# A change to a kernel

A Trainium2 kernel in raw Bass. Each change is traced through the code before it is run; then its result is given, and at the end why.

## The inputs

From the reference program:

~~~python
D_MODEL = 1024
BATCH = 1
SEQ = 128
DEPTH = 1
DEC_BATCH = 1
DEC_SEQ = 256
PAST_LEN = 128
GRID_W = 64
POOL_WIDTH = 512
POOL_GROUPS = 4
POOL_GROUP_DIM = POOL_WIDTH // POOL_GROUPS
POOL_WINDOWS = (2, 4, 8, 16)
MLSTM_HEADS = 4
MLSTM_HEAD_DIM = 128
MLSTM_WIDTH = MLSTM_HEADS * MLSTM_HEAD_DIM
MIX_WIDTH = POOL_WIDTH + MLSTM_WIDTH
N_DIR = 2
GATE_COLS = N_DIR * 2 * MLSTM_HEADS
IN_COLS = POOL_WIDTH + 4 * MLSTM_WIDTH + GATE_COLS
CHUNK = 64
N_EXPERTS = 64
TOP_K = 6
N_EXPERT_GROUPS = 8
TOPK_GROUPS = 4
EXPERT_DIM = 256
SHARED_DIM = 256
ROUTED_SCALE = 2.5
N_MOD = 6
EPS = 1e-6
kernel_name = "hybrid_pool_mlstm_moe_flow_step"
_drawn_inputs = setup_inputs
def setup_inputs(seed: int = 0) -> dict:
    key = jax.random.key(seed)
    ks = jax.random.split(key, 26)
    D = D_MODEL
    H, Dh = MLSTM_HEADS, MLSTM_HEAD_DIM
    def nrm(k, shape, s):
        return jax.random.normal(k, shape, jnp.float32) * s
    def gain(k):
        return 1.0 + nrm(k, (DEPTH, D), 0.05)
    b_i = nrm(ks[0], (DEPTH, N_DIR, 1, H), 0.1)
    b_f = 3.0 + 3.0 * jax.random.uniform(ks[1], (DEPTH, N_DIR, 1, H), jnp.float32)
    return {
        "x_prompt": nrm(ks[2], (BATCH, SEQ, D), 1.0),
        "x_sample": nrm(ks[3], (DEC_BATCH, DEC_SEQ, D), 1.0),
        "state_C": nrm(ks[4], (DEC_BATCH, DEPTH, N_DIR, H, Dh, Dh), 0.3),
        "state_n": nrm(ks[5], (DEC_BATCH, DEPTH, N_DIR, H, Dh), 0.3),
        "state_m": nrm(ks[6], (DEC_BATCH, DEPTH, N_DIR, H), 1.0),
        "c": nrm(ks[7], (DEC_BATCH, D), 1.0),
        "c_ctx": nrm(ks[8], (D,), 1.0),
        "w_ada": nrm(ks[9], (DEPTH, D, N_MOD * D), 0.5 * D ** -0.5),
        "b_ada": nrm(ks[10], (DEPTH, N_MOD * D), 0.1),
        "g_pre_mix": gain(ks[11]),
        "w_in": nrm(ks[12], (DEPTH, D, IN_COLS), D ** -0.5),
        "b_gate": jnp.concatenate([b_i, b_f], axis=2),
        "w_pool": nrm(ks[13], (DEPTH, POOL_GROUPS, POOL_GROUP_DIM, POOL_GROUP_DIM), POOL_GROUP_DIM ** -0.5),
        "pool_scale": 1.0 + nrm(ks[14], (DEPTH, POOL_WIDTH), 0.1),
        "w_out": nrm(ks[15], (DEPTH, MIX_WIDTH, D), MIX_WIDTH ** -0.5),
        "g_post_mix": gain(ks[16]),
        "g_pre_ffn": gain(ks[17]),
        "w_router": nrm(ks[18], (DEPTH, D, N_EXPERTS), D ** -0.5),
        "b_router": nrm(ks[19], (DEPTH, N_EXPERTS), 0.01),
        "w_expert_gu": nrm(ks[20], (DEPTH, N_EXPERTS, D, 2 * EXPERT_DIM), D ** -0.5),
        "w_expert_down": nrm(ks[21], (DEPTH, N_EXPERTS, EXPERT_DIM, D), EXPERT_DIM ** -0.5),
        "w_shared_gu": nrm(ks[22], (DEPTH, D, 2 * SHARED_DIM), D ** -0.5),
        "w_shared_down": nrm(ks[23], (DEPTH, SHARED_DIM, D), SHARED_DIM ** -0.5),
        "g_post_ffn": gain(ks[24]),
    }
def setup_inputs(seed=0):
    import zlib
    import numpy as np
    out = dict(_drawn_inputs(seed))
    spreads = {}
    factors = {'g_post_ffn': 4.048}
    for name, (base, spread) in spreads.items():
        noise = np.random.default_rng([zlib.crc32(name.encode()), seed]).standard_normal(out[name].shape)
        drawn = base * np.exp(spread * noise) if base else spread * noise
        out[name] = __import__('jax').numpy.asarray(drawn.astype(out[name].dtype))
    for name, factor in factors.items():
        out[name] = (out[name] * factor).astype(out[name].dtype)
    return out
~~~

## The kernel

This version passes the check below. Parts that the changes do not touch are left out, as marked.

~~~python
from contextlib import ExitStack
import numpy as np
import concourse.bass as bass
from concourse import mybir
P = 128
D = 1024
NC = D // P
T_CTX, T_LAT = 128, 256
T = T_CTX + T_LAT
NT = T // P
GRID_W = 64
WINDOWS = (2, 4, 8, 16)
H = 4
# ... lines 14 to 29 left out
FIXED = 4
TRIPLES = 6
# ... lines 32 to 43 left out
def plan():
    three = list(range(FIXED, FIXED + TRIPLES))
# ... lines 46 to 52 left out
    for _, name in where:
        if name == "3+1":
            groups.append([(three.pop(0), 3), (one.pop(0), 1)])
# ... lines 56 to 59 left out
    assert not three and not two and not one and len(groups) == FIXED // 2 + total
    out = []
    for g in groups:
        first, made = 0, []
        for r, n in g:
            assert n == blocks_of(r)
            made.append((r, first, n))
            first += n
        assert first == 4
# ... lines 69 to 104 left out
def box(n, w):
    m = np.zeros((n, n))
    for t in range(n):
        lo, hi = max(t - w // 2, 0), min(t + w - w // 2, n)
        m[t, lo:hi] = 1.0 / (hi - lo)
    return m
def pool_constants():
    c = np.zeros((P, len(WINDOWS), T_CTX + 2 * T_LAT), np.float32)
    for g, w in enumerate(WINDOWS):
        c[:, g, 0:T_CTX] = (box(T_CTX, w) - np.eye(T_CTX)).T
        lat = (np.kron(box(T_LAT // GRID_W, w), box(GRID_W, w)) - np.eye(T_LAT)).T
        c[:, g, T_CTX:] = lat.reshape(2, P, T_LAT).transpose(1, 0, 2).reshape(P, 2 * T_LAT)
    return c.reshape(P, -1)
class Chain:
    def __init__(self, engine, semaphore, count=0):
        self.engine, self.semaphore, self.count = engine, semaphore, count
    def add(self, instruction):
        instruction.then_inc(self.semaphore, 1)
        self.count = self.count + 1
    def wait(self):
        self.engine.wait_ge(self.semaphore, self.count)
    def link(self, instruction):
        self.add(instruction)
        self.wait()
def build_layer(nc, t_in, t_out):
    with ExitStack() as ctx:
        cursor = [(nc.sbuf_base + 31) // 32 * 32]
        def at(name, shape, offset, dt=F32):
            return nc.alloc_sbuf_tensor_at(name, shape, dt, offset=offset)
# ... lines 134 to 143 left out
        def sem(name):
            return ctx.enter_context(nc.semaphore(name))
# ... lines 146 to 152 left out
        tT_lo = at("tT_lo", [P, NC, T], cursor[0], F32R)
        hT_at = cursor[0]
        hT = place("hT", [P, NC, T])
        w_hi = [at(f"w_hi{k}", [P, NC // 2, MW], tail[k], F32R) for k in range(2)]
        tT_hi = [at(f"tT_hi{k}", [P, NC // 2, T], tail[2 + k], F32R) for k in range(2)]
# ... lines 158 to 166 left out
        BC = region(24576)
        Z = region(49152)
# ... lines 169 to 176 left out
        xn = at("xn", [P, NT, D], BC)
        g_in = at("g_in", [36, T], BC)
        g_lf = at("g_lf", [36, T], BC + 1536)
        g_t = at("g_t", [36, T], BC + 3072)
        g_b = at("g_b", [36, T], BC + 4608)
        g_u = at("g_u", [36, T], BC + 6144)
        g_mx = at("g_mx", [36, T], BC + 7680)
# ... lines 184 to 191 stand in the diff
        w_pool = at("w_pool", [P, len(WINDOWS), P], BC + 21248)
        g_nat = at("g_nat", [36, 3, T], BC + 15104)
        bc = at("bc", [P, 6, D], BC)
        hgT = at("hgT", [P, NC, P], BC)
        y_hi = at("y_hi", [P, D], BC + 4096, F32R)
        y_lo = at("y_lo", [P, D], BC + 8192, F32R)
        sil = at("sil", [P, F], BC + 12288)
        act = at("act", [P, 2, P], BC + 13312)
        actT = at("actT", [P, 2, P], BC + 14336)
        onehot = [at("onehot0", [P, NT, P], BC + 15360, F32R), at("onehot1", [P, NT, P], BC + 16896, F32R)]
        onehotT = [at("onehotT0", [P, NT, P], BC + 18432, F32R), at("onehotT1", [P, NT, P], Z + 24576, F32R)]
        posm = at("posm", [P, NT, NE], BC + 19968)
        comb = at("comb", [P, NT, NE], BC + 20736)
        comb2 = at("comb2", [P, NT, NE, 2], BC + 21984, F32R)
        wsl = at("wsl", [P, 2], BC + 21536)
        rank0 = at("rank0", [P, N_OVER + 2], BC + 21568)
# ... lines 208 to 214 left out
        poolm = at("poolm", [P, len(WINDOWS), T_CTX + 2 * T_LAT], Z + 32832)
# ... lines 216 to 218 left out
        modT = at("modT", [P, 2, NC, 2], Z + 47584)
# ... lines 220 to 263 left out
        psum = ctx.enter_context(nc.psum_tensor("psum", [P, 8 * 512], F32))
        def bank(b, a=0, z=512):
            return psum[:, 512 * b + a:512 * b + z]
        x_in, ct_in, const_in = sem("x_in"), sem("ct_in"), sem("const_in")
        rows_in, gate_in, pool_in = sem("rows_in"), sem("gate_in"), sem("pool_in")
# ... lines 269 to 276 left out
        mod_ready, modT_done, modT_ready = sem("mod_ready"), sem("modT_done"), sem("modT_ready")
        mod_a_ready, h1_act, h1_dve = sem("mod_a_ready"), sem("h1_act"), sem("h1_dve")
        wgp_ready, gates_done, z_done, z_act, z_dve = (
            sem("wgp_ready"), sem("gates_done"), sem("z_done"), sem("z_act"), sem("z_dve"))
        abs_ready, soft_ready, scans_ready, w_ready, nat_ready = (
            sem("abs_ready"), sem("soft_ready"), sem("scans_ready"), sem("w_ready"), sem("nat_ready"))
        gT_done, gT_ready, em_ready, ktok_done, ktok_ready = (
            sem("gT_done"), sem("gT_ready"), sem("em_ready"), sem("ktok_done"), sem("ktok_ready"))
        w_hi_ready, w_lo_ready, half_used = sem("w_hi_ready"), sem("w_lo_ready"), sem("half_used")
        th_ready, tl_ready, mhi_ready = sem("th_ready"), sem("tl_ready"), sem("mhi_ready")
# ... lines 287 to 315 left out
        def rows_to_dram(engine, m, first, end, semaphore):
            engine.dma_start(mod_dram[m, first:end, :].rearrange("i (j x) -> j i x", j=4), modrow[m:m + 97:32, first:end, :])\
                .then_inc(semaphore, 16)
        def row_from_dram(engine, dst, m, first, semaphore):
            engine.dma_start(dst, mod_dram[m:m + 1, first:first + 2, :].rearrange("m i x -> m (i x)").broadcast_to([P, D]))\
                .then_inc(semaphore, 16)
        w_ada = t_in["w_ada"][0].rearrange("(p c) n -> p c n", c=NC)
        w_in = t_in["w_in"][0].rearrange("(c p) n -> p c n", p=P)
        w_out = t_in["w_out"][0].rearrange("(c p) n -> p c n", p=P)
        w_sgu = t_in["w_shared_gu"][0].rearrange("(p c) n -> p c n", c=NC)
        w_sdn = t_in["w_shared_down"][0].rearrange("(p j) n -> p j n", j=2)
# ... lines 327 to 333 stand in the diff
        assert len(order) % SLOTS == 0 and chunk["s"] % SLOTS == SLOTS - 1
        def chunk_source(name):
            if name[0] == "a" and name != "a":
                i = int(name[1:])
                return w_ada[:, :, 512 * i:512 * (i + 1)]
# ... lines 339 to 346 left out
        z_units = ([("q", i) for i in range(H)] + [("k", i) for i in range(H)] + [("v", i) for i in range(NT)]
                   + [("o", i) for i in range(NT)] + [("u", i) for i in range(NT)])
        by_act = [n for n, (w, _) in enumerate(z_units) if w in "qko"]
        by_dve = [n for n, (w, _) in enumerate(z_units) if w in "vu"]
        ends = {n: w for n, (w, _) in enumerate(z_units) if n + 1 == len(z_units) or z_units[n + 1][0] != w}
        def wait_chunk(engine, name):
            engine.wait_ge(gu_used[chunk[name] % SLOTS], chunk[name] // SLOTS + 1)
        def wait_unit(engine, n):
            if n in ends:
                wait_chunk(engine, ends[n])
# ... lines 357 to 367 stand in the diff
                if half == 0:
                    engine.wait_ge(half_used, k // 2)
                else:
                    wait_chunk(engine, w)
        def low(engine, k):
            w, half = SPLIT[k]
            s = chunk[w] % SLOTS
            cs = slice(4 * half, 4 * half + 4)
            engine.wait_ge(w_hi_ready, k + 1)
            engine.tensor_tensor(w_lo[s][:, cs, :], w_gu[s][:, cs, :], w_hi[half][:, :, :].bitcast(F32), ALU.subtract)\
                .then_inc(w_lo_ready, 1)
        def three(t, out, lhs, rhs, start, stop):
            t.matmul(out, lhs[0], rhs[0], start=start, stop=False)
            t.matmul(out, lhs[0], rhs[1], start=False, stop=False)
            return t.matmul(out, lhs[1], rhs[0], start=False, stop=stop)
        SH_BANK = [0, 2, 4]
        STEPS = 8
        def natural(d, tile):
            if d == 0:
                return slice(P * tile, P * tile + P)
            first = T_CTX - 1 if tile == 0 else T - 1 - P * (tile - 1)
            last = first - P
            return slice(first, last if last >= 0 else None, -1)
# ... lines 391 to 420 left out
        def _(sp):
# ... lines 422 to 424 left out
            for i, name in enumerate(order):
# ... lines 426 to 485 left out
        def _(a):
            own = Chain(a, act_own)
            a.wait_ge(zeroed, 1)
            for m, name in enumerate(("c_ctx", "c")):
# ... lines 490 to 495 left out
            for i in range(NT):
                own.link(a.activation(hT[:, 0:4, 0:D // 4], x[:, i, :].rearrange("p (a b) -> p a b", a=4), ACT.Square,
                                      accum_out=sum_sq[:, i:i + 1]))
            a.activation(sum_sq, sum_sq, ACT.Sqrt, bias=eps, scale=1.0 / D).then_inc(sq_ready, 1)
            def high(k):
                w, half = SPLIT[k]
                i = chunk[w]
                a.wait_ge(gu_in[i % SLOTS], 16 * (i // SLOTS + 1))
# ... lines 504 to 519 stand in the diff
            a.dma_start(c0n[:, :, 0:DH], t_in["state_C"][0, 0].rearrange("d h k v -> k (d h) v")).then_inc(state_in, 16)
            with nc.allow_non_contiguous_dma(reason="a few hundred single values"):
                a.dma_start(pool_scale, t_in["pool_scale"][0].rearrange("(g e) -> e g", e=P)).then_inc(pool_in, 16)
                a.dma_start(c0n[:, :, DH:DV].rearrange("p r o -> p (r o)"),
                            t_in["state_n"][0, 0].rearrange("d h k -> k (d h)")).then_inc(state_in, 16)
            a.dma_start(w_router[:, :, :], t_in["w_router"][0].rearrange("(p c) n -> p c n", c=NC)).then_inc(router_in, 16)
            a.dma_start(b_router[:, :], t_in["b_router"][0:1, :].broadcast_to([P, NE])).then_inc(router_in, 16)
            def z_evac(n):
                w, i = z_units[n]
                wait_unit(a, n)
                if w == "q":
                    a.activation(qT[:, i, :], bank(z_bank(n), 0, T), ACT.Copy).then_inc(z_act, 1)
                elif w == "k":
# ... lines 533 to 555 stand in the diff
                    .then_inc(grow2_in, 16)
            high(6)
            high(7)
            a.wait_ge(gT_ready, 1)
            a.activation(emT[:, :, :], gT[:, 1, :, :], ACT.Exp, scale=-1.0).then_inc(em_ready, 1)
            high(8)
            for n in range(11, 14):
                z_evac(n)
            high(9)
            high(10)
            high(11)
            a.wait_ge(ktok_done, 1)
            a.activation(k_tok[:, :], bank(0), ACT.Copy).then_inc(ktok_ready, 1)
            a.wait_ge(pool_in, 48)
            def pool_out(g):
                a.wait_ge(yp_done, g + 1)
                a.activation(hT[:, g, :], bank(4 + g % 2, 0, T), ACT.Copy, scale=pool_scale[:, g:g + 1])\
                    .then_inc(yp_ready, 1)
            for g in range(4):
# ... lines 575 to 577 left out
                a.activation(dT[g % 2][:, :], bank(2 + g % 2, 0, T), ACT.Copy).then_inc(dT_ready, 1)
# ... lines 579 to 585 left out
            a.activation(tT_hi[0][:, :, :], hT[:, 0:4, :], ACT.Copy).then_inc(th_ready, 1)
            def numerators(n):
# ... lines 588 to 592 left out
                for i in range(1, NT):
                    a.activation(nd[n % 2][:, i, :], bank(7, DV * (i - 1), DV * i), ACT.Copy,
                                 scale=gT[:, 2, i, row:row + 1]).then_inc(nd_ready, 1)
                a.activation(c0n[:, row, :], bank(7, 2 * DV, 3 * DV), ACT.Copy).then_inc(c_ready, 1)
            def exponentials(n):
# ... lines 598 to 601 left out
                a.activation(kw[n % 2][:, :], k_tok[:, DH * h:DH * (h + 1)], ACT.Copy,
                             scale=gT[:, 2, 0, row:row + 1]).then_inc(kw_ready, 1)
# ... lines 604 to 606 left out
                for b, (ks, qs) in enumerate(blocks(d)):
                    src = em[d][:, qs, :] if ks == qs else bank(4 + d, P * qs, P * qs + P)
                    ins = a.activation(e_t[n % 2][:, b, :], src, ACT.Exp, bias=gT[:, 0, ks, row:row + 1])
# ... lines 610 to 625 left out
            for m in range(2):
                for k, first in enumerate((4, 8, 6)):
                    row_from_dram(a, bc[:, 3 * m + k, :], m, first, bc_in[m])
            for i in range(NT):
                a.wait_ge(mT_done, i + 1)
                a.activation(tT_hi[1][:, :, P * i:P * i + P], bank(6 + i % 2).rearrange("p (h t) -> p h t", h=H), ACT.Copy)\
                    .then_inc(mhi_ready, 1)
            def norm_mix(i):
# ... lines 634 to 638 left out
                a.activation(sum_sq[:, i:i + 1], sum_sq[:, i:i + 1], ACT.Sqrt, bias=eps, scale=1.0 / D)\
                    .then_inc(msq, 1)
            def norm_x1(i):
                a.wait_ge(x1_ready, i + 1)
                own.link(a.activation(junk[:, :], x[:, i, :], ACT.Square, accum_out=sum_sq2[:, i:i + 1]))
                a.activation(sum_sq2[:, i:i + 1], sum_sq2[:, i:i + 1], ACT.Sqrt, bias=eps, scale=1.0 / D)\
                    .then_inc(xsq, 1)
            def high_part(i):
                a.wait_ge(hp_ready, i + 1)
                a.activation(h_hi[:, i, :], hp[:, :], ACT.Copy).then_inc(hi_ready, 1)
            def h2T_evac(i):
                for half in range(2):
                    a.wait_ge(h2T_done, 2 * i + half + 1)
                    a.activation(hT[:, 4 * half:4 * half + 4, P * i:P * i + P],
                                 bank(2 * i + half).rearrange("p (c t) -> p c t", c=4), ACT.Copy).then_inc(h2T_ready, 1)
# ... lines 654 to 661 left out
            high(12)
            high(13)
# ... lines 664 to 679 left out
            def actT_evac(count):
                a.wait_ge(aT_done, count)
                a.activation(actT[:, :, :], bank(7, 0, F).rearrange("p (j s) -> p j s", j=2), ACT.Copy)\
# ... lines 683 to 687 left out
            def hg_evac(p):
                for n in range(2):
                    a.wait_ge(gathered, p * 2 + (n + 1))
                    a.activation(hg[:, 512 * n:512 * n + 512], bank(n), ACT.Copy).then_inc(hg_ready, 1)
            def hgT_evac(p):
                for n in range(2):
                    a.wait_ge(hgT_done, p * 2 + (n + 1))
                    a.activation(hgT[:, 4 * n:4 * n + 4, :].rearrange("p c s -> p (c s)"), bank(n), ACT.Copy)\
                        .then_inc(hgT_ready, 1)
            def group(p, s_last, loads):
# ... lines 698 to 704 left out
                a.activation(y_hi[:, :], bank(3, 0, 1024), ACT.Copy).then_inc(yhi_ready, 1)
# ... lines 706 to 728 left out
            for i in range(NT):
# ... lines 730 to 732 left out
                a.activation(sum_sq[:, i:i + 1], sum_sq[:, i:i + 1], ACT.Sqrt, bias=eps, scale=1.0 / D)\
                    .then_inc(fsq, 1)
        @block.vector
        def _(v):
            own = Chain(v, dve_own)
            own.add(v.memset(scT[:, :, :], 0.0))
            own.add(v.memset(small[:, :], 0.0))
            own.wait()
# ... lines 741 to 747 stand in the diff
            own.link(v.reciprocal(rstd, sum_sq))
            for i in range(NT):
                v.tensor_scalar(xn[:, i, :], x[:, i, :], rstd[:, i:i + 1], None, ALU.mult).then_inc(xn_ready, 1)
# ... lines 751 to 772 stand in the diff
            for c in range(NC // 2):
# ... lines 774 to 787 stand in the diff
                    ins = v.tensor_scalar(dst[32:36, P * tile:P * tile + P],
                                          bank(0, 0, T)[64 * b + 32:64 * b + 36, natural(1, tile)],
                                          b_gate[32:36, b:b + 1], None, ALU.add)
                    own.add(ins)
            own.wait()
            v.scalar_tensor_tensor(g_t[:, :], g_lf[:, :], -1.0, g_lf[:, :], ALU.mult, ALU.max).then_inc(abs_ready, 1)
            own.link(v.tensor_scalar(g_lf[:, :], g_lf[:, :], 0.0, None, ALU.min))
            v.wait_ge(soft_ready, 1)
            own.link(v.tensor_tensor(g_lf[:, :], g_lf[:, :], g_t[:, :], ALU.subtract))
            SEG = ((0, T_CTX), (T_CTX, T))
            for lo, hi in SEG:
                own.add(v.tensor_tensor_scan(g_b[:, lo:hi], g_lf[:, lo:hi], g_lf[:, lo:hi], 0.0, ALU.add, ALU.bypass))
            own.wait()
            own.link(v.tensor_tensor(g_u[:, :], g_in[:, :], g_b[:, :], ALU.subtract))
            for (lo, hi), init in zip(SEG, (0.0, m0)):
                own.add(v.tensor_tensor_scan(g_mx[:, lo:hi], g_u[:, lo:hi], g_u[:, lo:hi], init, ALU.max, ALU.max))
            own.wait()
            own.add(v.tensor_scalar(g_lf[:, :], g_mx[:, :], -1.0, None, ALU.mult))
            own.wait()
            v.tensor_tensor(g_b[:, :], g_b[:, :], g_mx[:, :], ALU.add).then_inc(scans_ready, 1)
            v.wait_ge(scans_ready, 1)
            v.wait_ge(w_ready, 2)
            for n, rows in enumerate((g_u, g_b, g_t)):
# ... lines 811 to 817 stand in the diff
                v.tensor_copy(v1[:, z_units[n][1], :, 0:DH], bank(z_bank(n)).rearrange("p (h e) -> p h e", h=H))\
# ... lines 819 to 825 stand in the diff
            one_plus(8, 2).then_inc(mods_final, 1)
            for n in range(14, 17):
                wait_unit(v, n)
                v.tensor_copy(u_tok[:, z_units[n][1], :], bank(z_bank(n))).then_inc(z_dve, 1)
            def outputs(n):
# ... lines 831 to 840 left out
                own.link(v.scalar_tensor_tensor(den, raw, -1.0, raw, ALU.mult, ALU.max))
                own.link(v.tensor_tensor(den, den, emT[:, :, row:row + 1].rearrange("p i o -> p (i o)"), ALU.max))
                own.link(v.reciprocal(rden, den))
                for i in range(NT):
                    dst = hsum[:, i, DH * h:DH * (h + 1)]
                    if d == 0:
                        ins = v.tensor_scalar(dst, t[:, i, 0:DH], rden[:, i:i + 1], None, ALU.mult)
                    else:
                        ins = v.scalar_tensor_tensor(dst, t[:, i, 0:DH], rden[:, i:i + 1], dst, ALU.mult, ALU.add)
# ... lines 850 to 862 left out
            def probabilities(n):
# ... lines 864 to 871 left out
                own.add(v.tensor_tensor(p_t[n % 2][:, 0:cut, :], e_t[n % 2][:, 0:cut, :],
                                        bank(sa, 0, P * cut).rearrange("p (b t) -> p b t", b=cut), ALU.mult))
                v.tensor_tensor(p_t[n % 2][:, cut:4, :], e_t[n % 2][:, cut:4, :],
                                rest.rearrange("p (b t) -> p b t", b=4 - cut), ALU.mult).then_inc(p_ready, 1)
# ... lines 876 to 885 left out
            for i in range(NT):
                v.tensor_tensor(hsum[:, i, :], hsum[:, i, :], o_tok[:, i, :], ALU.mult).then_inc(yml_ready, 1)
            for i in range(NT):
                v.wait_ge(mhi_ready, i + 1)
                v.tensor_tensor(tT_lo[:, 4:8, P * i:P * i + P], bank(6 + i % 2).rearrange("p (h t) -> p h t", h=H),
                                tT_hi[1][:, :, P * i:P * i + P].bitcast(F32), ALU.subtract).then_inc(mT_ready, 1)
            def bcast(k, i):
                return bc[:, k + 3 * (i > 0), :]
            def mix_normed(i):
# ... lines 895 to 899 left out
                v.scalar_tensor_tensor(tn[:, :], bank(2 * i, 0, 1024), rstd[:, i:i + 1], bcast(0, i), ALU.mult, ALU.mult)\
                    .then_inc(tn_ready, 1)
            def modulated(i):
# ... lines 903 to 908 left out
                own.link(v.scalar_tensor_tensor(hp[:, :], x[:, i, :], rstd2[:, i:i + 1], bcast(1, i), ALU.mult, ALU.mult))
# ... lines 910 to 913 left out
            def low_part(i):
                v.wait_ge(hi_ready, i + 1)
                v.tensor_tensor(h_lo[:, i, :], hp[:, :], h_hi[:, i, :].bitcast(F32), ALU.subtract)\
# ... lines 917 to 932 left out
            def sh_a(i):
# ... lines 934 to 936 left out
                v.tensor_tensor(act[:, :, :].rearrange("s j q -> s q j"), sil[:, :].rearrange("s (q j) -> s q j", j=2),
                                bank(SH_BANK[i], F, 2 * F).rearrange("s (q j) -> s q j", j=2), ALU.mult)\
# ... lines 939 to 961 left out
            own.link(v.tensor_scalar(gext[:, :, 0:NG], gsel, BIG, NEG, ALU.mult, ALU.add))
            for i in range(NT):
                own.add(v.tensor_tensor(ext[:, i, 0:NE].rearrange("p (g e) -> p g e", g=NG),
                                        biased[:, i, :].rearrange("p (g e) -> p g e", g=NG),
                                        gsel[:, i, :].unsqueeze(2).broadcast_to([P, NG, NE // NG]), ALU.mult))
# ... lines 967 to 992 left out
            v.tensor_tensor(modrow[:, 10:12, :], modrow[:, 10:12, :], grow[:, 0, :, :], ALU.mult).then_inc(grow2_ready, 1)
            own.link(v.tensor_tensor(comb[:, :, :], s_prob[:, :, :], emask[:, :, :], ALU.mult))
            own.link(v.tensor_reduce(wsum, comb[:, :, :], AX.X, ALU.add))
            own.link(v.reciprocal(wsum, wsum))
            for i in range(NT):
                own.add(v.tensor_scalar(comb[:, i, :], comb[:, i, :], wsum[:, i:i + 1], ROUTED_SCALE, ALU.mult, ALU.mult))
            own.wait()
            own.link(v.tensor_copy(comb2[:, :, :, 0], comb[:, :, :]))
            own.link(v.tensor_tensor(comb2[:, :, :, 1], comb[:, :, :], comb2[:, :, :, 0].bitcast(F32), ALU.subtract))
            v.wait_ge(pos_done, 1)
            ranks = bank(3, 0, NT * NE).rearrange("p (i e) -> p i e", i=NT)
            own.link(v.scalar_tensor_tensor(posm[:, :, :], ranks, 1.0, emask[:, :, :], ALU.add, ALU.mult))
            own.link(v.tensor_scalar(posm[:, :, :], posm[:, :, :], -1.0, None, ALU.add))
            counts = bank(3, NT * NE, NT * NE + NE)
            own.link(v.scalar_tensor_tensor(key[:, :], counts, float(NE), const[:, C_KEY:C_END], ALU.mult, ALU.add))
            own.link(v.tensor_tensor(own_key[:, :], key[0:NE, :], ident[0:NE, 0:NE], ALU.mult))
            own.link(v.tensor_reduce(items[0:NE, 0:1], own_key[:, :], AX.X, ALU.add))
            v.tensor_scalar(beaten[:, :], key[0:NE, :], items[0:NE, 0:1], None, ALU.is_lt).then_inc(beaten_ready, 1)
            def slots_of(e, par, column, first, width, after=None):
                own.add(v.tensor_copy(ident_w[:, :, P + 2 * column:P + 2 * column + 2],
                                      comb2[:, :, bass.ds(e, 1), :].rearrange("p i o w -> p i (o w)")))
                for i in range(NT):
                    dst = onehot[par][:, i, first:first + width]
# ... lines 1016 to 1022 left out
            def make_onehot(k):
                for column, (r, first, n) in enumerate(PLAN[k]):
                    e = r if r < FIXED else v.value_load(table_e[0:1, r:r + 1], min_val=0, max_val=NE - 1)
                    ins = slots_of(e, k % 2, column, BLOCK * first, BLOCK * n)
# ... lines 1027 to 1037 left out
            def onehot_T(p, par, parts):
# ... lines 1039 to 1041 left out
                for column, (first, end) in enumerate(parts):
                    q = slice(first, end)
# ... lines 1044 to 1055 left out
            own.link(v.scalar_tensor_tensor(ranked[:, :], ranks_of[0:NE, :], const[0:NE, C_INDEX:C_INDEX + 1],
                                            experts[0:NE, :], ALU.is_equal, ALU.mult))
            own.link(v.tensor_reduce(items[0:NE, 1:2], ranked[:, :], AX.X, ALU.add))
            v.tensor_scalar(diag_s[:, :], ident[0:NE, 0:NE], items[0:NE, 1:2], None, ALU.mult).then_inc(order_item_ready, 1)
# ... lines 1060 to 1063 left out
            own.link(v.tensor_scalar(alloc[:, :], ranks_of, float(FIRST_SINGLE), -float(BLOCK), ALU.is_ge, ALU.mult))
            own.link(v.tensor_scalar(part[:, :], ranks_of, float(FIXED + TRIPLES), float(BLOCK), ALU.is_lt, ALU.mult))
            own.link(v.tensor_tensor(alloc[:, :], alloc[:, :], part[:, :], ALU.add))
            own.link(v.tensor_scalar(part[:, :], ranks_of, float(FIXED), -float(BLOCK), ALU.is_lt, ALU.mult))
            own.link(v.scalar_tensor_tensor(alloc[:, :], alloc[:, :], float(CAP), part[:, :], ALU.add, ALU.add))
            own.link(v.tensor_tensor(part[:, :], counts, alloc[:, :], ALU.subtract))
# ... lines 1070 to 1076 left out
            own.link(v.scalar_tensor_tensor(mt, ix, const[:, C_RANK:C_RANK + 1], fl, ALU.is_equal, ALU.mult))
            own.link(v.tensor_tensor(match2[:, :, :], match[:, :, :],
                                     experts.unsqueeze(1).broadcast_to([P, ROUNDS, NE]), ALU.mult))
# ... lines 1080 to 1082 left out
            own.link(v.tensor_tensor(match2[:, :, :], match2[:, :, :], match[:, :, :], ALU.mult))
            own.link(v.tensor_reduce(items[:, 1:2], match2[:, :, :].rearrange("p r e -> p (r e)"), AX.X, ALU.add))
            own.link(v.tensor_scalar(items[:, 1:2], items[:, 1:2], FAR, None, ALU.add))
            own.add(v.tensor_scalar(diag_e[:, :], ident[:, 0:N_OVER + 2], items[:, 0:1], None, ALU.mult))
            v.tensor_scalar(diag_r[:, :], ident[:, 0:N_OVER + 2], items[:, 1:2], None, ALU.mult).then_inc(item_ready, 1)
            f_first(2)
            def group_output(p, par):
# ... lines 1090 to 1092 left out
                v.scalar_tensor_tensor(act[:, :, :].rearrange("s j q -> s q j"), sil[:, :].rearrange("s (q j) -> s q j", j=2),
                                       wsl[:, par:par + 1], bank(2, F, 2 * F).rearrange("s (q j) -> s q j", j=2),
                                       ALU.mult, ALU.mult).then_inc(a_ready, 1)
                f_add(p)
            def low_y(p):
                v.wait_ge(yhi_ready, p + 1)
                v.wait_ge(y_ready, p + 1)
                v.tensor_tensor(y_lo[:, :], bank(3, 0, 1024), y_hi[:, :].bitcast(F32), ALU.subtract).then_inc(y_ready, 1)
# ... lines 1101 to 1112 left out
            def over_count():
                own.link(v.tensor_scalar(match[0:1, 0, 0:OVER_PAIRS], const[0:1, C_IOTA:C_IOTA + OVER_PAIRS], 2.0,
                                         index[0:1, ROUNDS - 1, NE - 1:NE], ALU.mult, ALU.is_lt))
# ... lines 1116 to 1118 left out
                own.link(v.tensor_tensor(items[0:1, 3:4], items[0:1, 3:4], items[0:1, 4:5], ALU.subtract))
# ... lines 1120 to 1164 left out
            def gated(i):
                v.wait_ge(fsq, i + 1)
                own.link(v.tensor_tensor(hg[:, :], bank(2 * i, 0, 1024),
                                         gate_rows[:, min(i, 1), :], ALU.mult))
            def result(i):
                own.link(v.reciprocal(rstd[:, i:i + 1], sum_sq[:, i:i + 1]))
                v.scalar_tensor_tensor(x[:, i, :], hg[:, :], rstd[:, i:i + 1], x[:, i, :],
                                       ALU.mult, ALU.add)\
# ... lines 1173 to 1178 left out
        def _(g):
            g.wait_ge(zeroed, 2)
            ada_rows = t_in["b_ada"][0].rearrange("(i j x) -> j i x", i=12, j=4)
            for m in range(2):
                g.dma_start(modrow[m:m + 97:32, :, :], ada_rows).then_inc(rows_in, 16)
                for n, name in enumerate(("g_pre_mix", "g_post_mix", "g_pre_ffn")):
                    g.dma_start(grow[m:m + 97:32, n, :, :], t_in[name][0].rearrange("(i j x) -> j i x", i=2, j=4))\
                        .then_inc(rows_in, 16)
            g.dma_start(wgs[:, :, :], w_in[:, :, 5 * MW:5 * MW + 16]).then_inc(gate_in, 16)
            with nc.allow_non_contiguous_dma(reason="a few single gate and state values"):
                for d in range(2):
                    g.dma_start(b_gate[32 * d:32 * d + H, :], t_in["b_gate"][0, d].rearrange("g h -> h g"))\
# ... lines 1191 to 1200 stand in the diff
            g.wait_ge(hp_ready, NT)
            g.memset(y_hi[:, :].bitcast(F32), 0.0).then_inc(zeroed, 1)
            g.memset(y_lo[:, :].bitcast(F32), 0.0).then_inc(zeroed, 1)
            g.wait_ge(mods_final, 2)
            for i in range(NT):
# ... lines 1206 to 1218 left out
        def _(t):
            def ada(i):
                n = chunk[f"a{i}"]
                s = n % SLOTS
                if i == 0:
                    t.wait_ge(sc_ready, 1)
                t.wait_ge(gu_in[s], 16 * (n // SLOTS + 1))
# ... lines 1226 to 1231 stand in the diff
                                       scT[:, c, :], w_gu[s][:, c, P * j:P * j + P],
                                       start=(c == 0), stop=(c == NC - 1), tile_position=(0, 32 * j))
                ins.then_inc(gu_used[s], 1)
            ada(0)
            ada(1)
            t.wait_ge(const_in, 16)
            for i in range(NT):
                t.wait_ge(xn_ready, i + 1)
                for c in range(NC):
                    ins = t.transpose(psum[:, T * c + P * i:T * c + P * i + P], xn[:, i, P * c:P * c + P], ident)
            ada(2)
            ada(3)
            t.wait_ge(mod_a_ready, 1)
            for i in range(4):
# ... lines 1246 to 1265 stand in the diff
                        if half == 0 and prior is not None:
                            if prior in by_act:
                                t.wait_ge(z_act, by_act.index(prior) + 1)
                            else:
# ... lines 1270 to 1275 stand in the diff
                                            (tT_hi[half][:, j, :], tT_lo[:, c, :]), c == 0, c == NC - 1)
                            else:
                                cols = slice(P * i, P * (i + 1))
                                ins = three(t, bank(z_bank(n)), (tT_hi[half][:, j, cols], tT_lo[:, c, cols]),
                                            (w_hi[half][:, j, :], w_lo[s][:, c, :]), c == 0, c == NC - 1)
                        if half:
                            ins.then_inc(gu_used[s] if n in ends else z_done, 1)
                    if half == 0:
                        ins.then_inc(half_used, 1)
# ... lines 1285 to 1295 stand in the diff
                    for a_ in range(3):
                        for tile in range(NT):
                            col = T + 24 * a_ + 8 * tile
                            ins = t.matmul(bank(1, col, col + 2 * H), g_nat[:, a_, P * tile:P * tile + P],
# ... lines 1300 to 1307 stand in the diff
                ins = t.transpose(bank(0, DH * h, DH * (h + 1)), kT[:, h, 0:P], ident)
            ins.then_inc(ktok_done, 1)
            t.wait_ge(pool_in, 48)
            t.wait_ge(z_act, 11)
            t.wait_ge(z_dve, 6)
            def differences(g):
                if g >= 2:
                    t.wait_ge(dT_ready, g - 1)
                cols = slice(P * g, P * g + P)
                b = bank(2 + g % 2, 0, T)
                t.matmul(b[:, 0:T_CTX], u_tok[:, 0, cols], poolm[:, g, 0:T_CTX], start=True, stop=True)
                for k in range(2):
                    ins = t.matmul(b[:, T_CTX:T], u_tok[:, 1 + k, cols],
                                   poolm[:, g, T_CTX + T_LAT * k:T_CTX + T_LAT * (k + 1)], start=(k == 0), stop=(k == 1))
# ... lines 1322 to 1342 left out
            def minus_maxima(n):
# ... lines 1344 to 1346 left out
                q = slice(32 * d, 32 * d + H)
# ... lines 1348 to 1362 left out
            def wo_step(n, half, i):
                s = chunk[f"w{n}"] % SLOTS
                for j in range(4):
                    c = 4 * half + j
                    cols = slice(P * i, P * (i + 1))
                    ins = three(t, bank(2 * i + n), (tT_hi[half][:, j, cols], tT_lo[:, c, cols]),
                                (w_hi[half][:, j, :], w_lo[s][:, c, :]), c == 0, c == NC - 1)
                if half == 0 and i == NT - 1:
                    ins.then_inc(half_used, 1)
                elif half == 1 and i == NT - 1:
                    ins.then_inc(gu_used[s], 1)
# ... lines 1374 to 1380 stand in the diff
            for i in range(NT):
                t.wait_ge(yml_ready, i + 1)
                if i == 0:
                    t.wait_ge(unit_ready, 2 * H)
                    t.wait_ge(c_ready, 2 * H)
# ... lines 1386 to 1391 left out
            for step in range(3 * NT):
# ... lines 1393 to 1395 left out
                if i == 0:
                    t.wait_ge(w_lo_ready, SPLIT.index((f"w{n}", half)) + 1)
# ... lines 1398 to 1405 left out
            def sh_gu(i):
                t.wait_ge(gu_in[s_sh], 16 * PRE)
                for c in range(NC):
                    if c % 4 == 0:
                        t.wait_ge(h2T_ready, 2 * i + c // 4 + 1)
                    ins = t.matmul(bank(SH_BANK[i]), hT[:, c, P * i:P * i + P], w_gu[s_sh][:, c, :],
# ... lines 1412 to 1429 left out
            ada(10)
            ada(11)
# ... lines 1432 to 1439 left out
            for i in range(NT):
                for c in range(NC):
                    ins = t.matmul(bank(6, NE * i, NE * (i + 1)), hT[:, c, P * i:P * i + P], w_router[:, c, :],
# ... lines 1443 to 1491 left out
            def tiles_of(group_slots, width):
                made = []
                for s, first, end in group_slots:
                    for col in range(first, end, width):
                        made.append((s, slice(col, col + width), col + width == end))
# ... lines 1497 to 1609 left out
_OUTS = [(1, T_CTX, D), (1, T_LAT, D), (1, 1, 2, H, DH, DH), (1, 1, 2, H, DH), (1, 1, 2, H)]
def kernel(**inputs):
# ... lines 1612 to 1621 left out
    t_out = [nc.dram_tensor(f"out_{i}", shape, F32, kind="ExternalOutput").ap() for i, shape in enumerate(_OUTS)]
# ... lines 1623 to 1625 left out
~~~

## The check

Each version is built for the chip and then run in the instruction-level simulator with its race detector on. The run must end, and the outputs must be finite and agree with the reference within bounds. A version can fail by a data race, a semaphore race, a deadlock, NaN or inf, wrong values, a read of memory that it has not written, or a refusal by the build. The simulator fills memory that was never written with NaN and refuses most reads of bytes that still belong to an earlier tile. The race detector takes semaphore waits and drains, with what follows from them, as order. Queue order serves between TensorE's matmuls and transposes, except in the row-tile case below; on another engine it does not order a compute instruction's write after an earlier compute instruction's read, whatever the distance. It also counts as data races, when nothing orders them, two engines on one PSUM bank and 32-partition quadrant, reads included; two matmuls from different row tiles of one tiling mode into one bank and quadrant; and two Pool instructions in which different Q7 cores both read or both write the same 16 partitions, the cores being counted from each operand's start partition. A wait on an engine's compute instruction covers its earlier compute instructions. Most reads of SBUF or PSUM bytes last written under another tensor's name are refused, padding included.

## Change 1, to the kernel above

~~~diff
--- before.py
+++ after.py
@@ -184,8 +184,9 @@
         em = [at("em0", [P, NT, P], BC), at("em1", [P, NT, P], BC + 9280)]
         nd = [at("nd0", [P, NT, DV], BC + 6144), at("nd1", [P, NT, DV], BC + 7712)]
         kw = [at("kw0", [P, DH], BC + 10816), at("kw1", [P, DH], BC + 11328)]
-        wgp = at("wgp", [P, NC, 100], BC + 12288)
-        wgs = at("wgs", [P, NC, 16], BC + 15488)
+        wg_hi = at("wg_hi", [P, NC, P], BC + 12288, F32R)
+        wg_lo = at("wg_lo", [P, NC, P], BC + 16384, F32R)
+        wgs = at("wgs", [P, NC, 16], BC + 20480)
         e_t = [at("e0", [P, 4, P], BC + 15104), at("e1", [P, 4, P], BC + 17152)]
         p_t = [at("p0", [P, 4, P], BC + 19200), at("p1", [P, 4, P], BC + 21248)]
         dT = [at("dT0", [P, T], BC + 15104), at("dT1", [P, T], BC + 17152)]
@@ -327,7 +328,7 @@
         w_egu = t_in["w_expert_gu"][0].rearrange("e (p c) n -> e p c n", c=NC)
         w_edn = t_in["w_expert_down"][0].rearrange("e (p j) n -> e p j n", j=2)
         COL = {"u": 0, "q": MW, "k": 2 * MW, "v": 3 * MW, "o": 4 * MW}
-        order = ["a0", "a1", "a2", "a3", "q", "a4", "a5", "k", "a6", "a7", "v", "a8", "a9", "o", "u",
+        order = ["a0", "a1", "a2", "a3", "q", "a4", "a5", "k", "v", "a6", "a7", "o", "u", "a8", "a9",
                  "w0", "w1", "a10", "a11", "s"]
         chunk = {name: i for i, name in enumerate(order)}
         PRE = len(order) // SLOTS
@@ -357,11 +358,13 @@
             else:
                 engine.wait_ge(z_done, n + 1 - sum(m < n for m in ends))
         def z_bank(n):
-            return 2 + z_units[n][1]
+            w, i = z_units[n]
+            return (1, 2, 6, 7)[i] if w == "q" else 2 + i
         def before(n):
-            same = [m for m in range(n) if z_units[m][1] == z_units[n][1]]
+            same = [m for m in range(n) if z_bank(m) == z_bank(n)]
             return same[-1] if same else None
         SPLIT = [(w, half) for w in ("q", "k", "v", "o", "u", "w0", "w1") for half in range(2)]
+        PARTS = ((0, 2), (2, 4), (4, 8))
         def half_free(engine, k):
             if k >= 2:
                 w, half = SPLIT[k - 2]
@@ -504,16 +507,19 @@
                 half_free(a, k)
                 a.activation(w_hi[half][:, :, :], w_gu[i % SLOTS][:, 4 * half:4 * half + 4, :], ACT.Copy)\
                     .then_inc(w_hi_ready, 1)
+            high(0)
             a.wait_ge(modT_ready, 1)
             for c in range(NC // 2, NC):
                 for m, (lo, hi) in enumerate(((0, T_CTX), (T_CTX, T))):
                     a.activation(hT[:, c, lo:hi], psum[:, T * c + lo:T * c + hi], ACT.Identity,
                                  bias=modT[:, 0, c, m:m + 1], scale=modT[:, 1, c, m:m + 1]).then_inc(h1_act, 1)
-            high(0)
-            a.wait_ge(h1_dve, NC)
-            a.activation(tT_hi[0][:, :, :], hT[:, 0:4, :], ACT.Copy).then_inc(th_ready, 1)
-            a.wait_ge(h1_act, NC)
-            a.activation(tT_hi[1][:, :, :], hT[:, 4:8, :], ACT.Copy).then_inc(th_ready, 1)
+            for first, end in PARTS:
+                if first < 4:
+                    a.wait_ge(h1_dve, 2 * end)
+                else:
+                    a.wait_ge(h1_act, NC)
+                a.activation(tT_hi[first // 4][:, first % 4:end - 4 * (first // 4), :], hT[:, first:end, :], ACT.Copy)\
+                    .then_inc(th_ready, 1)
             high(1)
             a.dma_start(poolm[:, :, :].rearrange("p g n -> p (g n)"), t_in["pool_constants"]).then_inc(pool_in, 16)
             a.dma_start(w_pool[:, :, :], t_in["w_pool"][0].rearrange("g c e -> c g e")).then_inc(pool_in, 16)
@@ -533,23 +539,23 @@
                     a.activation(kT[:, i, :], bank(z_bank(n), 0, T), ACT.Copy, scale=DH ** -0.5).then_inc(z_act, 1)
                 else:
                     a.activation(o_tok[:, i, :], bank(z_bank(n)), ACT.Sigmoid).then_inc(z_act, 1)
-            a.wait_ge(abs_ready, 1)
-            own.link(a.activation(g_t[:, :], g_t[:, :], ACT.Exp, scale=-1.0))
-            a.activation(g_t[:, :], g_t[:, :], ACT.Ln, bias=1.0).then_inc(soft_ready, 1)
             high(2)
             for n in range(4):
                 z_evac(n)
             high(3)
+            a.wait_ge(abs_ready, 1)
+            own.link(a.activation(g_t[:, :], g_t[:, :], ACT.Exp, scale=-1.0))
+            a.activation(g_t[:, :], g_t[:, :], ACT.Ln, bias=1.0).then_inc(soft_ready, 1)
+            high(4)
+            for n in range(4, 8):
+                z_evac(n)
+            high(5)
             a.wait_ge(scans_ready, 1)
             a.activation(g_t[:, 0:T_CTX], g_u[:, 0:T_CTX], ACT.Exp, bias=g_lf[:, T_CTX - 1:T_CTX]).then_inc(w_ready, 1)
             a.activation(g_t[:, T_CTX:T], g_lf[:, T_CTX:T], ACT.Exp, bias=m0).then_inc(w_ready, 1)
             for d in range(2):
                 a.dma_start(t_out[4][0, 0, d].rearrange("(h o) -> h o", o=1),
                             g_b[32 * d:32 * d + H, T_CTX - 1:T_CTX]).then_inc(m_out, 16)
-            high(4)
-            for n in range(4, 8):
-                z_evac(n)
-            high(5)
             a.wait_ge(mod_a_ready, 1)
             for m in range(2):
                 a.dma_start(grow[m:m + 97:32, 0, :, :], t_in["g_post_ffn"][0].rearrange("(i j x) -> j i x", i=2, j=4))\
@@ -741,7 +747,8 @@
             v.memset(eps, EPS).then_inc(zeroed, 1)
             own.add(v.memset(modrow[:, :, :], 0.0))
             v.memset(grow[:, :, :, :], 0.0).then_inc(zeroed, 1)
-            own.add(v.memset(wgp[:, :, :], 0.0))
+            own.add(v.memset(wg_hi[:, :, :].bitcast(F32), 0.0))
+            own.add(v.memset(wg_lo[:, :, :].bitcast(F32), 0.0))
             own.add(v.memset(v1[:, :, :, DH:DV], 1.0))
             own.wait()
             v.wait_ge(sq_ready, 1)
@@ -751,22 +758,25 @@
             def ada_evac(i):
                 if i == 0:
                     v.wait_ge(rows_in, 16 * 8)
-                wait_chunk(v, f"a{max(i, 3)}")
+                wait_chunk(v, f"a{max(i, 2 + i % 2)}")
                 b = 6 + i % 2
                 v.tensor_tensor(modrow[:, i, :], bank(b, P * (i % 4), P * (i % 4) + P), modrow[:, i, :], ALU.add)\
                     .then_inc(mod_ready, 1)
             def one_plus(i, g):
                 return v.scalar_tensor_tensor(modrow[:, i:i + 2, :], modrow[:, i:i + 2, :], 1.0, grow[:, g, :, :],
                                               ALU.add, ALU.mult)
-            for i in range(4):
+            v.wait_ge(gate_in, 16 * 5)
+            for d in range(2):
+                for g in range(2):
+                    here = slice(64 * g + 32 * d, 64 * g + 32 * d + H)
+                    there = slice(8 * d + 4 * g, 8 * d + 4 * g + H)
+                    own.link(v.tensor_copy(wg_hi[:, :, here], wgs[:, :, there]))
+                    v.tensor_tensor(wg_lo[:, :, here], wgs[:, :, there], wg_hi[:, :, here].bitcast(F32), ALU.subtract)\
+                        .then_inc(wgp_ready, 1)
+            for i in (0, 2, 1, 3):
                 ada_evac(i)
             v.wait_ge(mod_ready, 4)
             one_plus(2, 0).then_inc(mod_a_ready, 1)
-            v.wait_ge(gate_in, 16 * 5)
-            for d in range(2):
-                for g in range(2):
-                    v.tensor_copy(wgp[:, :, 64 * g + 32 * d:64 * g + 32 * d + H], wgs[:, :, 8 * d + 4 * g:8 * d + 4 * g + H])\
-                        .then_inc(wgp_ready, 1)
             v.wait_ge(modT_done, 1)
             v.tensor_copy(modT[:, :, :, :].rearrange("p a c m -> p (a c m)"), bank(6, P, P + 32)).then_inc(modT_ready, 1)
             v.wait_ge(modT_ready, 1)
@@ -774,14 +784,12 @@
                 for m, (lo, hi) in enumerate(((0, T_CTX), (T_CTX, T))):
                     v.tensor_scalar(hT[:, c, lo:hi], psum[:, T * c + lo:T * c + hi], modT[:, 1, c, m:m + 1],
                                     modT[:, 0, c, m:m + 1], ALU.mult, ALU.add).then_inc(h1_dve, 1)
-            low(v, 0)
-            for half in range(2):
-                cs = slice(4 * half, 4 * half + 4)
-                v.wait_ge(gates_done, half + 1)
-                v.wait_ge(th_ready, half + 1)
-                v.tensor_tensor(tT_lo[:, cs, :], hT[:, cs, :], tT_hi[half][:, :, :].bitcast(F32), ALU.subtract)\
+            for n, (first, end) in enumerate(PARTS):
+                v.wait_ge(th_ready, n + 1)
+                v.tensor_tensor(tT_lo[:, first:end, :], hT[:, first:end, :],
+                                tT_hi[first // 4][:, first % 4:end - 4 * (first // 4), :].bitcast(F32), ALU.subtract)\
                     .then_inc(tl_ready, 1)
-            v.wait_ge(gates_done, 2)
+            v.wait_ge(gates_done, 1)
             for b, dst in enumerate((g_in, g_lf)):
                 own.add(v.tensor_scalar(dst[0:32, :], bank(0, 0, T)[64 * b:64 * b + 32, :], b_gate[0:32, b:b + 1], None, ALU.add))
                 for tile in range(NT):
@@ -811,7 +819,7 @@
                 v.tensor_copy(g_nat[0:32, n, :], rows[0:32, :]).then_inc(nat_ready, 1)
                 v.tensor_copy(g_nat[32:36, n, 0:T_CTX], rows[32:36, natural(1, 0)]).then_inc(nat_ready, 1)
                 v.tensor_copy(g_nat[32:36, n, T_CTX:T], rows[32:36, T - 1:T_CTX - 1:-1]).then_inc(nat_ready, 1)
-            for i in range(4, 8):
+            for i in range(4, 6):
                 ada_evac(i)
             for n in range(8, 11):
                 wait_unit(v, n)
@@ -819,7 +827,7 @@
                     .then_inc(z_dve, 1)
             v.wait_ge(gT_done, 1)
             v.tensor_copy(gT[:, :, :, :].rearrange("p a i r -> p (a i r)"), bank(1, T, T + 72)).then_inc(gT_ready, 1)
-            for i in range(8, 10):
+            for i in range(6, 10):
                 ada_evac(i)
             v.wait_ge(mod_ready, 10)
             v.tensor_tensor(modrow[:, 4:6, :], modrow[:, 4:6, :], grow[:, 1, :, :], ALU.mult).then_inc(mods_final, 1)
@@ -1191,10 +1199,9 @@
                         .then_inc(gate_in, 16)
                     g.dma_start(m0[32 * d:32 * d + H, :], t_in["state_m"][0, 0, d].rearrange("(h o) -> h o", o=1))\
                         .then_inc(gate_in, 16)
-            g.wait_ge(w_lo_ready, 1)
-            for k in range(1, 12):
+            for k in range(12):
                 low(g, k)
-            g.wait_ge(th_ready, 3)
+            g.wait_ge(th_ready, len(PARTS) + 1)
             g.tensor_tensor(tT_lo[:, 0:4, :], hT[:, 0:4, :], tT_hi[0][:, :, :].bitcast(F32), ALU.subtract).then_inc(tl_ready, 1)
             low(g, 12)
             low(g, 13)
@@ -1226,6 +1233,7 @@
                 b = 6 + i % 2
                 if i >= 4:
                     t.wait_ge(mod_ready, max(i - 1, 4))
+                    t.wait_ge(z_act, min(i - 1, 4))
                 for c in range(NC):
                     for j in range(4):
                         ins = t.matmul(bank(b, P * (i % 4), P * (i % 4) + P)[32 * j:32 * j + 32, :],
@@ -1246,20 +1254,13 @@
                 ins = t.matmul(bank(6, P + 8 * i, P + 8 * i + 8), modrow[:, i, :],
                                ident.rearrange("p (j r) -> p j r", j=4)[:, :, 0:2], start=True, stop=True)
             ins.then_inc(modT_done, 1)
-            t.wait_ge(wgp_ready, 4)
-            t.wait_ge(h1_act, NC)
-            t.wait_ge(h1_dve, NC)
-            for c in range(NC):
-                ins = t.matmul(bank(0, 0, T)[0:100, :], wgp[:, c, :], hT[:, c, :], start=(c == 0), stop=(c == NC - 1))
-                if c % 4 == 3:
-                    ins.then_inc(gates_done, 1)
             def z_chunk(w):
                 units = [n for n, (name, _) in enumerate(z_units) if name == w]
                 s = chunk[w] % SLOTS
                 for half in range(2):
                     t.wait_ge(w_lo_ready, SPLIT.index((w, half)) + 1)
                     if w == "q":
-                        t.wait_ge(tl_ready, half + 1)
+                        t.wait_ge(tl_ready, 1 if half == 0 else len(PARTS))
                     for n in units:
                         i = z_units[n][1]
                         prior = before(n)
@@ -1270,6 +1271,8 @@
                                 t.wait_ge(z_dve, by_dve.index(prior) + 1)
                         for j in range(4):
                             c = 4 * half + j
+                            if n == 0 and c == PARTS[1][0]:
+                                t.wait_ge(tl_ready, 2)
                             if w in "qk":
                                 cols = slice(DH * i, DH * (i + 1))
                                 ins = three(t, bank(z_bank(n), 0, T), (w_hi[half][:, j, cols], w_lo[s][:, c, cols]),
@@ -1285,11 +1288,16 @@
             for w in "qkvou":
                 z_chunk(w)
                 if w == "q":
+                    t.wait_ge(wgp_ready, 4)
+                    for c in range(NC):
+                        ins = three(t, bank(0, 0, T), (wg_hi[:, c, :], wg_lo[:, c, :]),
+                                    (tT_hi[c // 4][:, c % 4, :], tT_lo[:, c, :]), c == 0, c == NC - 1)
+                    ins.then_inc(gates_done, 1)
                     ada(4)
                     ada(5)
-                if w == "k":
-                    ada(6)
-                    ada(7)
+                if w == "o":
+                    ada(8)
+                    ada(9)
                 if w == "v":
                     t.wait_ge(w_ready, 2)
                     t.wait_ge(nat_ready, 9)
@@ -1300,8 +1308,8 @@
                                            ident[0:36, 0:64].rearrange("p (d r) -> p d r", d=2)[:, :, 0:H],
                                            start=True, stop=True)
                     ins.then_inc(gT_done, 1)
-                    ada(8)
-                    ada(9)
+                    ada(6)
+                    ada(7)
             t.wait_ge(z_act, 8)
             t.wait_ge(abs_ready, 1)
             for h in range(H):
@@ -1374,7 +1382,7 @@
                 elif half == 1 and n == 1:
                     ins.then_inc(wo_done, 1)
             t.wait_ge(w_lo_ready, SPLIT.index(("w0", 0)) + 1)
-            t.wait_ge(tl_ready, 3)
+            t.wait_ge(tl_ready, len(PARTS) + 1)
             t.wait_ge(p_ready, 2 * H)
             for i in range(NT):
                 wo_step(0, 0, i)
~~~

### Trace

1. Hunks in order.
- a. `wgp` is replaced by `wg_hi` (BC+12288), `wg_lo` (BC+16384), F32R [P,8,128]; `wgs` moves to BC+20480.
- b. `order`: k, v, a6, a7, o, u, a8, a9.
- c. `z_bank`: q units go to banks 1, 2, 6, 7; `before` goes by bank; `PARTS` is new.
- d. ACT: `high(0)` moves earlier; `tT_hi` is written in three parts; `th_ready` reaches 3.
- e. ACT: softplus moves after `high(3)`, the scan exponentials after `high(5)`.
- f. DVE: two memsets.
- g. DVE: new `ada_evac` wait, order 0, 2, 1, 3; the gate weights are split.
- h. DVE: `low(v, 0)` and the `gates_done` waits in the loop are removed; `tT_lo` in three parts.
- i, j. DVE: `ada_evac` 4–5, then 6–9.
- k. Pool: `low` 0–11; `th_ready` 4.
- l. PE: `ada` waits on `z_act`.
- m. PE: the old gate matmuls are removed; new `tl_ready` waits.
- n. PE: gate `three` into bank 0 after q; `ada(6,7)` after v, `ada(8,9)` after o; `tl_ready` 4.

2. PSUM at the start. The transposes write columns `T*c` up to 3072, banks 0–5. Chunk c covers 384c..384c+384: c0 bank 0, c1 banks 0–1, c2 banks 1–2 (768..1152), c3 bank 2 (1152..1536), c4 bank 3 onward. DVE reads c=0..3 (`h1_dve`, two per chunk), so banks 0–2; ACT reads c=4..7, banks 3–5. The two readers share no bank.

3. Removed waits. The old gate block held `wgp_ready` 4, `h1_act` 8 and `h1_dve` 8 ahead of all z matmuls. `z_chunk("q")` now starts after `w_lo_ready` 1 and `tl_ready` 1 only.

4. What does `tl_ready` 1 imply? It follows `th_ready` 1, which follows `a.wait_ge(h1_dve, 2 * end)` with end=2, so 4: chunks 0 and 1. The increment itself sits on a DVE `tensor_tensor` issued after all eight `h1_dve` instructions, since the `PARTS` loop follows the c loop on DVE. The check counts a wait on an engine's compute instruction as covering its earlier compute instructions. So `tl_ready` 1 covers the reads of c2 and c3, and q0 writing bank 1 at c=0 and q1 writing bank 2 come after them. Likewise `th_ready` 1 is issued after the eight `h1_act` activations, so banks 3–5 are free as well.

5. Banks 6 and 7 for q2 and q3. Bank 7 was read by `ada_evac(1)`, `(3)`, bank 6 by `ada_evac(0)`, `(2)` and the `modT` copy. All are DVE instructions ahead of the `tl_ready` increment, hence ordered.

6. `ada_evac` waits. i=0 and 2 wait for a2, i=1 and 3 for a3. While DVE reads bank 6, PE runs `ada(3)` in bank 7. The next PE write to bank 6 is the `modT` matmul, behind `mod_a_ready` 1, which follows `mod_ready` 4. Evac 0 reads columns 0..128 of bank 6 after a2 is complete; a2's `start` clears bits, not data, per the Trainium skill, "PSUM — Partial Sum Buffer".

7. `ada(4)` writes bank 6 and waits on `z_act` min(3,4)=3, the evacuation of q2 in bank 6. `ada(5)` writes bank 7 and waits on 4, that of q3. Matching. k0 (bank 2) has `before` = q1, `z_act` 2; k1..k3 (banks 3–5) have no prior and are covered by step 4. The `gT` matmuls into bank 1 follow `w_ready` 2, issued on ACT after `z_evac(0)`.

8. SBUF operands. q0 reads c=0,1 after `tl_ready` 1, c=2,3 after 2, half 1 after 3. ACT part (4,8) slices `tT_hi[1][:, 0:4]`; part (2,4) slices `[2:4]`. `tT_lo` is placed at `cursor[0]`, as is `hT`, so the subtract overwrites `hT` in place after ACT has read that part (`th_ready` n+1). DVE's own writes of `hT` are covered through ACT's `h1_dve` wait. Chunk pitch is T in both names, so parts do not overlap. The old `gates_done` waits protected PE's reads of `hT`, which are gone.

9. Gate matmuls. Columns 0, 32, 64, 96 plus 4 fit in 128; output partitions 0..127 of bank 0. The rest of `wg_hi`, `wg_lo` comes from the memsets under the same names. `own.link` orders the copy before the subtract. `gates_done` gets one increment and one wait. Bank 0 was last read by DVE c0, c1, covered in step 4. The memsets write F32R tensors through an F32 view, and PE consumes them as float32r; whether the build accepts that producer, the Trainium skill does not say.

10. Aliases. `wg_hi` 12288..16384, `wg_lo` 16384..20480, `wgs` 20480..20992; `xn` ends at 12288, `w_pool` starts at 21248. `g_nat` (15104..19712) is written by DVE after `gates_done` 1 and all its columns and 36 rows are rewritten under its name. `dT`, `e_t`, `p_t` come later, behind `ktok_done`. The `wgs` DMA touches no bytes that the memsets write.

11. Pool's `low(g, 0)`. It waits on `w_hi_ready` 1 from the earlier `high(0)`, which needs only chunk q's load (index 4). With 20 chunks and `s` in the last slot, that load waits at most on a0..a3; `SLOTS` and the load loop are left out.

12. Cycle test, by PE order: q, gates, a4, a5, k, v, gT, a6, a7, o, a8, a9, u.
- ACT `high(2)` needs `half_used` 1 and chunk k (index 7), loaded after a4, a5 (5, 6). k's slot was last used by index 7−SLOTS. `SLOTS` divides 20; for 4 that is a3, for 5 a2. Free. Then `z_evac` 0–3 release `ada(4)`, `ada(5)`.
- `high(3)` needs q done; `abs_ready` needs `gates_done`. `high(4)` needs v (index 8), slot of q or a3, and k half 0. `high(5)` needs k done. PE's v then needs `z_act` for k, supplied before `high(5)`. `scans_ready` depends on `soft_ready` only.
- `ada(5)` needs `mod_ready` 4; `ada(6)` needs 5, `ada(7)` 6, from DVE's evacs 4–5, issued after the `g_nat` copies. Those need `w_ready` 2, available after `high(5)`.
- DVE then evacuates v, copies `gT`, evacuates 6–9. o needs `z_dve` for v. `ada(8)` needs `mod_ready` 7, `ada(9)` 8. Available.

13. The order of u against a8, a9. `order` loads u at index 12, a8 at 13, a9 at 14, but PE consumes a8, a9 before u. With 4 slots a8 reuses a6's slot, a9 a7's, u v's; with 5, a8 reuses v's, a9 a6's, u k's. All are released before o ends. Per-slot counts keep their order. On ACT, `high(8)` needs u loaded and o half 0; `high(9)` needs o done. DVE's `ada_evac(8)`, `(9)` precede the u evacuations, matching PE. No cycle.

14. Bank conflicts among a6..a9. Evac 6 reads bank 6 while a7 writes bank 7; a8 writes bank 6 after `mod_ready` 7, which is evac 6; a9 after 8, evac 7. Evac 4 reads bank 6, a5 writes 7. Evac order from 4 up is ascending, so the counts name the right evacuations.

15. Counts. `th_ready`: three parts plus the later copy make 4, Pool waits on 4. `tl_ready`: three from DVE, the fourth from Pool, far later and behind `th_ready` 4. Pool's `low(g, k)` sequence is the sole source of `w_lo_ready`.

16. Weighing. No certain fault follows from the printed lines. The riskiest new access is q0 and q1 writing banks 1 and 2 with the `h1_dve` wait removed; `t.wait_ge(tl_ready, 1 ...)` closes it, being on a later DVE instruction. Residual risk lies in the float32r memsets and the unseen slot count. The forecast is a pass.

Verdict before the run: it passes the check (chance of passing: 72 in 100).

### Result

The version passed the check. It also gave the right result on a Trainium2 chip.

## Why change 1 passed

A near version failed with a data race:

~~~text
PsumBankConflict: PSUM bank conflict (core 0): Activation READ(psum) and the earlier DVE READ(psum) both use PSUM bank 0, partitions 0-31, and nothing orders them: the earlier instruction is DVE instruction #29 and engine Activation is only synchronized with DVE instructions through #26.
[cut]
~~~

From that version to this one (the hunks that bear on the fault; 5 others are left out):

~~~diff
--- before.py
+++ after.py
@@ -509,8 +510,15 @@
             high(0)
             a.wait_ge(modT_ready, 1)
-            for c in range(NC):
+            for c in range(NC // 2, NC):
                 for m, (lo, hi) in enumerate(((0, T_CTX), (T_CTX, T))):
-                    a.activation(tT_hi[c // 4][:, c % 4, lo:hi], psum[:, T * c + lo:T * c + hi], ACT.Identity,
+                    a.activation(hT[:, c, lo:hi], psum[:, T * c + lo:T * c + hi], ACT.Identity,
                                  bias=modT[:, 0, c, m:m + 1], scale=modT[:, 1, c, m:m + 1]).then_inc(h1_act, 1)
+            for first, end in PARTS:
+                if first < 4:
+                    a.wait_ge(h1_dve, 2 * end)
+                else:
+                    a.wait_ge(h1_act, NC)
+                a.activation(tT_hi[first // 4][:, first % 4:end - 4 * (first // 4), :], hT[:, first:end, :], ACT.Copy)\
+                    .then_inc(th_ready, 1)
             high(1)
             a.dma_start(poolm[:, :, :].rearrange("p g n -> p (g n)"), t_in["pool_constants"]).then_inc(pool_in, 16)
@@ -773,13 +781,12 @@
             v.tensor_copy(modT[:, :, :, :].rearrange("p a c m -> p (a c m)"), bank(6, P, P + 32)).then_inc(modT_ready, 1)
             v.wait_ge(modT_ready, 1)
-            for half in range(2):
-                cs = slice(4 * half, 4 * half + 4)
-                for c in range(4 * half, 4 * half + 4):
-                    for m, (lo, hi) in enumerate(((0, T_CTX), (T_CTX, T))):
-                        v.tensor_scalar(hT[:, c, lo:hi], psum[:, T * c + lo:T * c + hi], modT[:, 1, c, m:m + 1],
-                                        modT[:, 0, c, m:m + 1], ALU.mult, ALU.add).then_inc(h1_dve, 1)
-                v.wait_ge(h1_dve, NC * (half + 1))
-                v.wait_ge(h1_act, NC * (half + 1))
-                v.tensor_tensor(tT_lo[:, cs, :], hT[:, cs, :], tT_hi[half][:, :, :].bitcast(F32), ALU.subtract)\
+            for c in range(NC // 2):
+                for m, (lo, hi) in enumerate(((0, T_CTX), (T_CTX, T))):
+                    v.tensor_scalar(hT[:, c, lo:hi], psum[:, T * c + lo:T * c + hi], modT[:, 1, c, m:m + 1],
+                                    modT[:, 0, c, m:m + 1], ALU.mult, ALU.add).then_inc(h1_dve, 1)
+            for n, (first, end) in enumerate(PARTS):
+                v.wait_ge(th_ready, n + 1)
+                v.tensor_tensor(tT_lo[:, first:end, :], hT[:, first:end, :],
+                                tT_hi[first // 4][:, first % 4:end - 4 * (first // 4), :].bitcast(F32), ALU.subtract)\
                     .then_inc(tl_ready, 1)
             v.wait_ge(gates_done, 1)
~~~

The place most likely to break is the first evacuation of the transposed `xn` from PSUM, where ACT and DVE both start on `modT_ready` 1 with no wait on each other.

The rule stands in the check and in the Trainium skill, "PSUM — Partial Sum Buffer": two engines on one bank and 32-partition quadrant collide, read against read included. The message agrees.

The loop bounds keep it right. With T = 384, chunk c covers columns 384c to 384c+384. DVE's `for c in range(NC // 2)` reads columns 0 to 1536, banks 0–2. ACT's `for c in range(NC // 2, NC)` reads 1536 to 3072, banks 3–5. The split falls on the bank edge 3 × 512. ACT then builds `tT_hi` from `hT` in SBUF, behind `a.wait_ge(h1_dve, 2 * end)` or `a.wait_ge(h1_act, NC)`.

In the near version ACT ran `for c in range(NC)` and wrote `tT_hi` straight from `psum[:, T * c + lo:T * c + hi]`, while DVE read the same eight chunks into `hT`. Both began at c = 0, in bank 0, the bank that the message names. The pair is likely ACT's first activation and one of DVE's first `tensor_scalar` reads; the message gives no source lines.

The passing version also gave the right result on a chip. No chip run of the near version is shown.

The trace in hindsight. The forecast was right. Step 2 decided it: DVE on banks 0–2, ACT on banks 3–5, the separation that the near version lacked. Step 4 closed the removed waits; step 16 ranked that risk above step 2's.

Step 10 holds for `dT` and `e_t`: ACT writes them after its `ktok_done` wait, and `ktok_done` sits on a PE transpose issued after the gate and `gT` matmuls, so it covers their reads. The wait of `p_t` on DVE is left out.

Step 12's "`scans_ready` depends on `soft_ready` only" is loose: DVE also waits for `gates_done` 1 before it, but `soft_ready` already follows that through `abs_ready`.

Steps 11 to 13 rested on a guessed `SLOTS` and the unseen load loop. The result settles that doubt and step 9's on the float32r memsets: the build accepted them and no deadlock arose.

To carry over. When ACT and DVE evacuate one PSUM tensor at the same time, turn each engine's column range into banks of 512 fp32 columns and check that the ranges share no bank and quadrant, or that a wait orders them; two reads conflict as well.
